# A change to a kernel

A Trainium2 kernel in raw Bass. Each change is traced through the code before it is run; then its result is given, and at the end why.

## The inputs

From the reference program:

~~~python
D_MODEL = 1024
BATCH = 1
SEQ = 512
DEPTH = 1
CHUNK = 64
HEAD_DIM = 64
N_HEADS_A = 8
N_HEADS_B = 8
WIDTH_A = N_HEADS_A * HEAD_DIM
WIDTH_B = N_HEADS_B * HEAD_DIM
Q_BLOCK = 128
LEFT_CHUNKS = 8
BAND_CHUNKS = LEFT_CHUNKS + 1
BAND = BAND_CHUNKS * CHUNK
REL_CLIP = 128
N_REL = 2 * REL_CLIP + 1
D_FF = 2816
EPS = 1e-6
N_MOD = 9
FORGET_BIAS_CENTER = 3.0
NEG_INF = -1e30
IN_SIZES = (WIDTH_A, WIDTH_A, WIDTH_A, N_HEADS_A, WIDTH_B, WIDTH_B, WIDTH_B, D_MODEL, D_MODEL)
IN_COLS = sum(IN_SIZES)
kernel_name = "hybrid_fox_chunkrel_macaron_block"
_drawn_inputs = setup_inputs
def setup_inputs(seed: int = 0) -> dict:
    key = jax.random.key(seed)
    ks = jax.random.split(key, 24)
    nrm = lambda k, shape, s: jax.random.normal(k, shape, jnp.float32) * s
    L, D = DEPTH, D_MODEL
    return {
        "x": nrm(ks[0], (BATCH, SEQ, D), 1.0),
        "c": nrm(ks[1], (BATCH, D), 1.0),
        "ada_w": nrm(ks[2], (L, D, N_MOD * D), 0.5 * D ** -0.5),
        "ada_b": nrm(ks[3], (L, N_MOD * D), 0.02),
        "norm_ffn1": 1.0 + nrm(ks[4], (L, D), 0.05),
        "ffn1_w_gate": nrm(ks[5], (L, D, D_FF), D ** -0.5),
        "ffn1_w_up": nrm(ks[6], (L, D, D_FF), D ** -0.5),
        "ffn1_w_down": nrm(ks[7], (L, D_FF, D), D_FF ** -0.5),
        "norm_mix": 1.0 + nrm(ks[8], (L, D), 0.05),
        "mix_w_in": nrm(ks[9], (L, D, IN_COLS), D ** -0.5),
        "forget_b": FORGET_BIAS_CENTER + nrm(ks[10], (L, N_HEADS_A), 0.1),
        "branch_gate_b": nrm(ks[11], (L, 2 * D), 0.02),
        "rel_bias": nrm(ks[12], (L, N_HEADS_B, N_REL), 0.5),
        "branch_w_a": nrm(ks[13], (L, WIDTH_A, D), WIDTH_A ** -0.5),
        "branch_w_b": nrm(ks[14], (L, WIDTH_B, D), WIDTH_B ** -0.5),
        "mix_w_out": nrm(ks[15], (L, D, D), D ** -0.5),
        "norm_ffn2": 1.0 + nrm(ks[16], (L, D), 0.05),
        "ffn2_w_gate": nrm(ks[17], (L, D, D_FF), D ** -0.5),
        "ffn2_w_up": nrm(ks[18], (L, D, D_FF), D ** -0.5),
        "ffn2_w_down": nrm(ks[19], (L, D_FF, D), D_FF ** -0.5),
        "final_norm": 1.0 + nrm(ks[20], (D,), 0.05),
    }
def setup_inputs(seed=0):
    import zlib
    import numpy as np
    out = dict(_drawn_inputs(seed))
    spreads = {}
    factors = {'ada_b': 4.029,
     'norm_ffn1': 7.643,
     'norm_mix': 8.0,
     'forget_b': 64.0,
     'branch_gate_b': 50.826,
     'rel_bias': 5.314,
     'norm_ffn2': 7.763}
    for name, (base, spread) in spreads.items():
        noise = np.random.default_rng([zlib.crc32(name.encode()), seed]).standard_normal(out[name].shape)
        drawn = base * np.exp(spread * noise) if base else spread * noise
        out[name] = __import__('jax').numpy.asarray(drawn.astype(out[name].dtype))
    for name, factor in factors.items():
        out[name] = (out[name] * factor).astype(out[name].dtype)
    return out
~~~

## The kernel

This version passes the check below. Parts that the changes do not touch are left out, as marked.

~~~python
from contextlib import ExitStack
import concourse.bass as bass
from concourse import mybir
ALU = mybir.AluOpType
ACT = mybir.ActivationFunctionType
F32 = mybir.dt.float32
F32R = mybir.dt.float32r
BF16 = mybir.dt.bfloat16
ds = bass.ds
P = 128
EPS = 1e-6
NEG_INF = -1e30
BIG = 3.0e38
def hybrid_block(nc, x, c, ada_w, ada_b, norm_ffn1, ffn1_w_gate, ffn1_w_up, ffn1_w_down,
# ... lines 15 to 17 left out
    DT = D // P
    TT = SEQ // P
    FF = ffn1_w_gate.shape[2]
    FT = FF // P
# ... lines 22 to 29 left out
    UT = 8
# ... lines 31 to 37 left out
    U_FA = U_DN1 + 3 * DT
    U_MIX = [U_FA + 1, 0]
# ... lines 40 to 64 left out
    ADA0, ADA1, ADA2 = 4, FT // 2 - 1, DT // 2
# ... lines 66 to 71 left out
    N_LAST = ADA2 * AC2 // P
# ... lines 73 to 75 left out
    assert (ADA0 + ADA1) * AC + ADA2 * AC2 == N_MOD * D
    ctx = ExitStack()
    with ctx:
# ... lines 79 to 125 left out
            adac2 = sb("adac2", [P, ADA2, AC2], stack=in_ffn)
# ... lines 127 to 151 left out
            bias = sb("bias", [P, 2, SEQ], stack=in_mix)
# ... lines 153 to 159 left out
        modrows = prm_in[0:ADA1 * AC // P, :]
# ... lines 161 to 179 left out
        mod_d = nc.dram_tensor("mod_d", [1, ADA1 * AC], F32, kind="Internal").ap()
# ... lines 181 to 208 left out
        ada_step = sem("ada_step")
# ... lines 210 to 212 left out
        ada_sum = sem("ada_sum")
# ... lines 214 to 248 left out
        bias_in = sem("bias_in")
# ... lines 250 to 258 left out
        biased = sem("biased")
# ... lines 260 to 293 left out
        HOME = {U_FA - 3: (pair_of(hH, 6), pair_of(hL, 6)), U_FA - 2: (pair_of(hH, 4), pair_of(hL, 4)),
                U_FA + 2: (wH_y[1][:, :], wL_y[1][:, :]), U_FA + 3: (ptH[:, :UT * P], ptL[:, :UT * P]),
# ... lines 296 to 313 left out
        def sp_ffn(sp, w_gate, w_up, w_down, u_gu, u_dn, ada):
# ... lines 315 to 324 left out
            with sp.Fori(0, DT // 2) as i:
                for k in range(6):
                    k0, n = PARTS[k % 3]
                    sp_load(sp, u_dn, 6, i, k, tiles_of(w_down, ds(i * 2 * P + (k // 3) * P, P), n, k0))
                    if ada and k < 2:
                        sp_ada(sp, ADA1, i, k, i * AC2 + (ADA0 + ADA1) * AC, AC2)
# ... lines 331 to 354 left out
        def _(sp):
# ... lines 356 to 379 left out
            sp_load(sp, U_FA, 0, 0, 0, tiles_of(mix_w_in, slice(OFF_F, OFF_F + P)))
# ... lines 381 to 396 left out
        @block.gpsimd
        def _(pool):
            pool.wait_ge(consts_v, 3)
            nc.gpsimd.affine_select(out=ident[:, :], in_=ident[:, :], compare_op=ALU.not_equal, fill=1.0, base=0,
                                    pattern=[[-1, P]], channel_multiplier=1).then_inc(ident_made, 1)
            def first_rows(b):
                pool.wait_ge(adas_in[b][0], 32)
                nc.gpsimd.tensor_scalar(adasp[:, b, :], adas[:, b, 0, :], csilu[:, 0:1], None, ALU.mult).then_inc(adasp_step, 1)
                for k in range(1, ROWS_P):
                    scaled = sqx[:, 0:AC] if k % 2 else sqx[:, AC:]
                    pool.wait_ge(adasp_step, (b * ROWS_P + k) * 2 - 1 - b)
                    nc.gpsimd.tensor_scalar(scaled, adas[:, b, k, :], csilu[:, k:k + 1], None, ALU.mult).then_inc(adasp_step, 1)
                    pool.wait_ge(adasp_step, (b * ROWS_P + k) * 2 - b)
                    nc.gpsimd.tensor_tensor(adasp[:, b, :], scaled, adasp[:, b, :], ALU.add).then_inc(adasp_step, 1)
            def relative_table():
                pool.wait_ge(unit_done, 2)
                pool.dma_start(rel[:, :], rel_bias[0, :, :]).then_inc(rel_in, 16)
                pool.wait_ge(rel_in, 16)
                half = SEQ + P - (N_REL - 1)
                nc.gpsimd.tensor_copy(relx[:, :half], rel[:, N_REL - 1:N_REL].to_broadcast([HB, half])).then_inc(relx_done, 1)
                nc.gpsimd.tensor_copy(relx[:, half:], rel[:, N_REL - 1:0:-1]).then_inc(relx_done, 1)
                pool.wait_ge(relx_done, 2)
                pool.dma_start(relx_d, relx[:, :]).then_inc(relx_out, 16)
                pool.wait_ge(relx_out, 16)
                pool.dma_start(rels_d[:, :, 0:SEQ + 7], bass.AP(relx_d.tensor, P - 7, [[SEQ + P, HB], [-8, 16], [1, SEQ + 7]])
                               ).then_inc(rels_out, 16)
                pool.wait_ge(rels_out, 16)
            def relative_biases(i):
                skewed = bass.AP(rels_d.tensor, 2 * i * 16 * (SEQ + 8) + 7, [[SEQ + 8, 32], [-1, 8], [1, SEQ]])
                pool.dma_start(relb_d[2 * i:2 * i + 2, :, :].rearrange("h (a b) s -> (h a) b s", b=8), skewed).then_inc(relb_out, 16)
            def biases_b(i):
                pool.wait_ge(biased, 8 * i + START)
                pool.dma_start(bias[:, :, :], relb_d.rearrange("h p s -> p h s")[:, 2 * i:2 * i + 2, :]).then_inc(bias_in, 16)
                pool.wait_ge(bias_in, 16 * (i + 1))
                late = bias[:, :, SEQ - P // 2:]
                nc.gpsimd.affine_select(out=late, in_=late, compare_op=ALU.is_ge, fill=NEG_INF, base=-P // 2,
                                        pattern=[[0, 2], [0, P // 2]], channel_multiplier=1).then_inc(bias_masked, 1)
            def biases_a(i):
                if i:
                    pool.wait_ge(biased, 8 * (PAIRS + i) + START)
                for t in T_ORDER:
                    w = P * (t + 1)
                    pool.dma_start(biasA[:, :, T_OFF[t]:T_OFF[t] + w],
                                   negF_d[2 * i:2 * i + 2, 0:w].partition_broadcast(P)).then_inc(biasA_in, 16)
                pool.wait_ge(biasA_in, 16 * TT * (i + 1))
                for t in T_ORDER:
                    own = biasA[:, :, T_OFF[t] + P * t:T_OFF[t] + P * (t + 1)]
                    nc.gpsimd.affine_select(out=own, in_=own, compare_op=ALU.is_ge, fill=NEG_INF, base=0,
                                            pattern=[[0, 2], [-1, P]], channel_multiplier=1).then_inc(biasA_masked, 1)
            pool.wait_ge(ssq_x, TT)
            for n in range(N_NORMS):
                ts = HALF_T[(n - 1) % 2] if n else slice(0, TT)
                pool.wait_ge(ms_done, n + 1)
                nc.gpsimd.tensor_tensor(nrm[:, 1, ts], nrm[:, 0, ts], mhalf[:, ts], ALU.pow).then_inc(pow_done, 1)
                if n == 0:
                    for b in range(ADA0):
                        first_rows(b)
                    pool.wait_ge(pow_done, 1)
                    def row_out(i):
                        pool.wait_ge(mod_done, i + 1 + START)
                        pool.dma_start(mod_d[:, ds(i * AC, AC)], modrow).then_inc(modrow_out, 16)
                    row_out(0)
                    relative_table()
                    for i in range(PAIRS):
                        relative_biases(i)
                        row_out(i + 1)
                    with pool.Fori(PAIRS + 1, ADA1) as i:
                        row_out(i)
                    pool.wait_ge(modrow_out, 16 * ADA1)
                    pool.dma_start(modrows, mod_d.rearrange("a (r n) -> (a r) n", n=P)).then_inc(modrows_in, 16)
                if n == 2:
                    pool.wait_ge(unit_done, U_FA)
                    nc.gpsimd.memset(f32(qL[:, :, :]), 0.0).then_inc(qL_zeroed, 1)
                    pool.wait_ge(relb_out, 16 * PAIRS)
                    biases_b(0)
                    biases_b(1)
                    pool.wait_ge(negF_done, 1)
                    pool.dma_start(negF_d, fgate[:, 5, :]).then_inc(negF_out, 16)
                    pool.wait_ge(negF_out, 16)
                    pool.wait_ge(unit_done, U_FA + 3)
                    biases_a(0)
                    biases_b(2)
                    biases_b(3)
                    for i in range(1, PAIRS):
                        biases_a(i)
        @block.scalar
        def _(act):
            def wait_apart(s, v):
                act.wait_ge(s, v)
            def prep(base, stride, i, k, n=UT):
                u = base + k
                if u >= U_END:
                    return
                s = u % 2
                act.wait_ge(raw_in[s], landed(base, stride, i, k))
                if u >= 2:
                    act.wait_ge(unit_done, u - 1 + i * stride)
                nc.scalar.activation(wH[s][:, :n * P], raw[s][:, :n * P], ACT.Copy).then_inc(hi_done, 1)
            def first_prep(u, units):
                r, h, _, landed_in = first_slot(u if u < N_FIRST else u - N_FIRST)
                act.wait_ge(landed_in, 16 if u < N_FIRST else 32)
                if units:
                    act.wait_ge(unit_done, units)
                nc.scalar.activation(h[:, :], r[:, :], ACT.Copy).then_inc(hi_done, 1)
            def prep_home(u, units):
                act.wait_ge(raw_in[u % 2], landed(u, 0, 0, 0))
                act.wait_ge(unit_done, units)
                nc.scalar.activation(home(u)[0], raw[u % 2][:, :], ACT.Copy).then_inc(hi_done, 1)
            def normed():
                for d in range(DT):
                    if d == 2:
                        for u in (2, 3):
                            first_prep(u, 0)
                    act.wait_ge(tmp_done, d + 1)
                    nc.scalar.activation(hH[:, d, :], tmp[:, d % 2, :], ACT.Identity,
                                         bias=mod[:, M_SH[0] + d:M_SH[0] + d + 1]).then_inc(hH_done, 1)
            def half_high(n, e, tiles):
                for d in tiles:
                    act.wait_ge(tmp_done, (2 * n - 1 + e) * DT + d + 1)
                    nc.scalar.activation(hH[:, d, HALF[e]], tmp[:, d % 2, HALF[e]], ACT.Identity,
                                         bias=mod[:, M_SH[n] + d:M_SH[n] + d + 1]).then_inc(hH_done, 1)
            def half_square(m, d, e, nth):
                act.wait_ge(xh_done[m], nth)
                nc.scalar.activation(tmp[:, d % 2, HALF[e]], xT[:, d, HALF[e]], ACT.Square).then_inc(sqh_done[m], 1)
            def gate_up(n, u0, ada):
                def silu(i, k):
                    act.wait_ge(prod_done[n][k // 2], i + START)
                    act.wait_ge(unit_done, i * 4 + u0 + k + 1)
                    nc.scalar.activation(sg[:, k // 2, :], bank[:, k, :], ACT.Silu).then_inc(silu_done[n][k // 2], 1)
                def hi(i, j):
                    wait_apart(prod_done[n][j], i + 1 + START)
                    nc.scalar.activation(actH[:, ds(i * 2 + j, 1), :], pr[:, j:j + 1, :], ACT.Copy).then_inc(actH_done[n], 1)
                for j in range(2):
                    if ada:
                        first_prep(N_FIRST + j, j + 1)
                    else:
                        prep_home(u0 + N_FIRST + j, u0 + (1, N_FIRST)[j])
                    silu(0, 2 * j)
                for j in range(2):
                    hi(0, j)
                with act.Fori(1, FT // 2) as i:
                    for k in range(4):
                        if ada and k == 3:
                            act.wait_ge(ada_step, i * DT)
                            nc.scalar.activation(adacH[:, :], adac[:, :], ACT.Copy).then_inc(ada_hi, 1)
                        prep(u0, 4, i, k + 2)
                        if k % 2 == 0:
                            silu(i, k)
                        else:
                            hi(i, k // 2)
            def squares(m, j, i):
                act.wait_ge(ssqa_done[m], i * 2 + j + START)
                wait_apart(x_done[m][j], i + 1 + START)
                nc.scalar.activation(tmp[:, j:j + 1, :], xT[:, ds(i * 2 + j, 1), :], ACT.Square).then_inc(sq_done[m], 1)
            def down(n, m, u0):
                def body(i):
                    for k in range(6):
                        prep(u0, 6, i, k + 2, PARTS[(k + 2) % 3][1])
                        if k % 3 == 2:
                            squares(m, k // 3, i)
                            if n == 1:
                                t = ds(i * 2 + k // 3, 1)
                                nc.scalar.activation(xg[:, t, :], xT[:, t, :], ACT.Copy,
                                                     scale=prm[:, ds(i * 2 + (C_NF + k // 3), 1)]).then_inc(xg_done, 1)
                with act.Fori(0, DT // 2 - 1) as i:
                    body(i)
            def last_down(m, u0):
                i, u7 = DT // 2 - 1, u0 + 3 * DT - 3
                prep(u0, 6, i, 2, PARTS[2][1])
                prep_home(u7, u0)
                prep_home(u7 + 1, u0)
                squares(m, 0, i)
                if m == 2:
                    last_scaled(DT - 2, slice(0, SEQ))
                act.wait_ge(raw_in[(u7 + 2) % 2], landed(u7 + 2, 0, 0, 0))
                act.wait_ge(unit_done, u7 - 1)
                nc.scalar.activation(home(u7 + 2)[0][:, :PARTS[2][1] * P], raw[(u7 + 2) % 2][:, :PARTS[2][1] * P],
                                     ACT.Copy).then_inc(hi_done, 1)
                if m == 0:
                    prep_home(U_FA, u7)
                act.wait_ge(ssqa_done[m], DT - 2 + START)
                half_square(m, DT - 1, 0, 1)
            def last_scaled(t, cols):
                nc.scalar.activation(xg[:, t, cols], xT[:, t, cols], ACT.Copy,
                                     scale=prm[:, C_NF + t:C_NF + t + 1]).then_inc(xg_done, 1)
            def to_out():
                for e in range(2):
                    if e:
                        half_square(2, DT - 1, e, e + 1)
                    last_scaled(DT - 1, HALF[e])
                    act.wait_ge(newton, 3 * (N_NORMS - 1 + e))
                    for t in range(e * TT // 2, (e + 1) * TT // 2):
                        act.wait_ge(yt_done[0], t + 1)
                        nc.scalar.activation(y_row(t)[:, :SEQ], bank[:, Y_BANK[0][t], :], ACT.Copy,
                                             scale=nrm[:, 4, t:t + 1]).then_inc(y_ready[0], 1)
                act.wait_ge(y_ready[0], TT)
# ... lines 593 to 607 stand in the diff
                act.wait_ge(yH_ready, DT)
                prep_home(U_OUT + 6, U_OUT)
                prep_home(U_OUT + 7, U_OUT)
                squares(1, 0, i)
                prep_home(U_GU2, U_OUT + 5)
                act.wait_ge(ssqa_done[1], 4 + START)
                half_square(1, 5, 0, 1)
                act.wait_ge(ssqa_done[1], 5 + START)
                half_square(1, 6, 0, 2)
                prep_home(U_GU2 + 1, U_OUT)
                act.wait_ge(ssqh_done, 1)
                half_square(1, 7, 0, 3)
                prep_home(U_GU2 + 2, U_OUT)
                half_square(1, 5, 1, 4)
                half_high(2, 0, range(0, 2))
                half_square(1, 6, 1, 5)
                half_high(2, 0, range(2, 4))
                act.wait_ge(ssqh_done, 3)
                half_square(1, 7, 1, 6)
                prep_home(U_GU2 + 3, U_OUT + 6)
                half_high(2, 0, range(4, DT))
                half_high(2, 1, range(DT))
            def forget_exp():
                act.wait_ge(fa_act, 1)
                nc.scalar.activation(fgate[:, 1, :], fgate[:, 0, :], ACT.Exp, scale=-1.0).then_inc(fa_act, 1)
            def forget_logs():
                act.wait_ge(fa_act, 2)
                nc.scalar.activation(fgate[:, 2, :], fgate[:, 1, :], ACT.Ln, bias=1.0).then_inc(fa_act, 1)
                act.wait_ge(fa_act, 3)
                nc.scalar.activation(fgate[:, 4, :], fgate[:, 2, :], ACT.Exp, scale=-1.0).then_inc(fa_act, 1)
            def pairs(br):
                u0 = U_MIX[br]
                def body(i, first=False):
                    for pp in range(2):
                        g = i * 2 + (4 * br + pp)
                        k0 = 5 * pp
                        made = first and pp == 0
                        for k, dst, sc in ((0, qHH, SCALE), (1, kHL, 1.0)):
                            if not made:
                                prep(u0, 10, i, k0 + k + 2)
                            act.wait_ge(s_done, g * 8 + START)
                            act.wait_ge(unit_done, i * 10 + u0 + k0 + k + 1)
                            for other in range(2 - k):
                                for h in range(2):
                                    nc.scalar.activation(dst[head_rows(h ^ other), h, :], bank[head_rows(h), k, :], ACT.Copy,
                                                         scale=sc).then_inc(qhi, 1)
                        if made:
                            forget_exp()
                            prep(u0, 10, i, k0 + 3)
                        act.wait_ge(unit_done, i * 10 + u0 + k0 + 3)
                        nc.scalar.activation(vT[:, :], bank[:, B_V if made else 0, :], ACT.Copy).then_inc(v_copied, 1)
                        if made:
                            forget_logs()
                        prep(u0, 10, i, k0 + 4)
                        for h in range(2):
                            for n, t in enumerate(T_ORDER):
                                w = P * (t + 1)
                                act.wait_ge(biased, g * 8 + (4 * h + n + 1) + START)
                                nc.scalar.activation(prob[:, h, T_OFF[t]:T_OFF[t] + w], prob[:, h, T_OFF[t]:T_OFF[t] + w],
                                                     ACT.Exp, scale=-1.0, bias=negmax[:, h, t:t + 1],
                                                     accum_out=rowsum[:, h, t:t + 1]).then_inc(exp_done, 1)
                            if h == 0:
                                act.wait_ge(v_turned, g + 1)
                                for e in range(2):
                                    nc.scalar.activation(vHL[:, e, :, head_rows(e)], turned_v(e), ACT.Copy).then_inc(vhi, 1)
                        def gate(n):
                            wait_apart(unit_done, i * 10 + u0 + k0 + 4 + n)
                            col = i * 4 + C_GB + ORDER[br] * DT + 2 * pp + n
                            nc.scalar.activation(gbuf[:, ds(i * 4 + 2 * pp + n, 1), :], bank[:, n:n + 1, :], ACT.Identity,
                                                 bias=prm[:, ds(col, 1)]).then_inc(d_free[n], 1)
                        def turned_hi(h):
# ... lines 679 to 745 left out
            act.wait_ge(unit_done, U_FA + 1)
# ... lines 747 to 762 left out
        def _(dve):
# ... lines 764 to 789 left out
            def ada_row(i):
                dve.wait_ge(ada_sum, i)
# ... lines 792 to 861 left out
            def half_tiles(n, e, d):
                q = 2 * n - 1 + e
                for t in (d, d + 1):
                    scaled(n, q, t, HALF[e], B_BC[e])
                for t in (d, d + 1):
                    low(n, q, t, HALF[e])
            def prep_home(u, n=UT):
                dve.wait_ge(hi_done, u + 1)
                h, l = home(u)
                V.tensor_tensor(l[:, :n * P], raw[u % 2][:, :n * P], f32(h[:, :n * P]), ALU.subtract).then_inc(lo_done, 1)
# ... lines 872 to 914 left out
            def gate_up(n, u0, ada):
# ... lines 916 to 940 left out
                for j in range(2):
                    if ada:
                        first_prep(N_FIRST + j)
                    else:
                        prep_home(u0 + N_FIRST + j)
                    product(0, j)
                for j in range(2):
                    lo(0, j)
                if ada:
                    body(1)
                with dve.Fori(1 + int(ada), FT // 2) as i:
                    body(i)
            def residual(m, j, i, b, u):
                dve.wait_ge(unit_done, u)
                V.scalar_tensor_tensor(out=xT[:, ds(i * 2 + j, 1), :], in0=bank[:, b:b + 1, :],
                                       scalar=gres[:, m, ds(i * 2 + j, 1)], in1=xT[:, ds(i * 2 + j, 1), :],
                                       op0=ALU.mult, op1=ALU.add).then_inc(x_done[m][j], 1)
            def add_squares(m, j, i):
                if isinstance(i, int) and 2 * i + j == DT - 1:
                    return
                dve.wait_ge(sq_done[m], i * 2 + j + 1)
                dve.wait_ge(ssqa_done[m], i * 2 + j + START)
                V.tensor_tensor(ssqa[:, :], ssqa[:, :], tmp[:, j, :], ALU.add).then_inc(ssqa_done[m], 1)
            def down(n, m, u0, ada):
                def columns():
                    c0, c1 = ADA0 * AC // P, (ADA0 + ADA1) * AC // P
                    dve.wait_ge(ada_sum, ADA1 + 1)
                    V.tensor_tensor(mod[:, c0:c1], bank[:, B_ADA, 0:c1 - c0], prm[:, C_AB + c0:C_AB + c1], ALU.add).then_inc(mod_done, 1)
                    dve.wait_ge(mod_done, ADA1 + 1 + START)
                    V.tensor_scalar(gres[:, 0, :], mod[:, M_G[0]:M_G[0] + DT], 0.5, None, ALU.mult).then_inc(cols_done, 1)
                    scale_columns(1, C_NM)
                    V.tensor_copy(gres[:, 1, :], mod[:, M_G[1]:M_G[1] + DT]).then_inc(cols_done, 1)
                    dve.wait_ge(cols_done, 3)
                def body(i):
                    for k in range(6):
                        if ada and isinstance(i, int) and i == 0 and k == 2:
                            columns()
                        if k % 3 == 2:
                            residual(m, k // 3, i, 5 + k // 3, i * 6 + u0 + k + 1)
                        prep(u0, 6, i, k + 2, PARTS[(k + 2) % 3][1])
                        if k % 3 == 2:
                            add_squares(m, k // 3, i)
                        if ada and k in (1, 3):
                            ada_rows(ADA1, i, range(4 * (k // 2), 4 * (k // 2) + 4), AC2, adac2[:, ds(i, 1), :])
                if ada:
                    body(0)
                with dve.Fori(int(ada), DT // 2 - 1) as i:
                    body(i)
            def last_down(m, u0):
                i, u7 = DT // 2 - 1, u0 + 3 * DT - 3
                def ada_half(q):
                    ada_rows(ADA1, i, range(4 * q, 4 * q + 4), AC2, adac2[:, i:i + 1, :])
                prep(u0, 6, i, 2, PARTS[2][1])
                prep_home(u7)
                if m == 0:
                    ada_half(0)
                prep_home(u7 + 1)
                residual(m, 0, i, 5, u7)
                add_squares(m, 0, i)
                prep_home(u7 + 2, PARTS[2][1])
                if m == 0:
                    prep_home(U_FA)
                    ada_half(1)
                half_residual(m, DT - 1, 0, 1, B_DOWN[0])
            def to_out():
                for e in range(2):
                    if e:
                        half_residual(2, DT - 1, e, U_END, B_DOWN[e])
                    mean_squares(N_NORMS - 2 + e, HALF_T[e])
                    rstd(N_NORMS - 2 + e, HALF_T[e])
                    for t in range(e * TT // 2, (e + 1) * TT // 2):
                        dve.wait_ge(yt_done[1], t + 1)
                        V.tensor_scalar(y_row(t)[:, SEQ:], bank[:, Y_BANK[1][t], :], nrm[:, 4, t:t + 1], None,
                                        ALU.mult).then_inc(y_ready[1], 1)
            def to_mix():
                mean_squares(1, HALF_T[0])
                diagonals(1, HALF_T[0])
                prep_home(U_FA + 1)
# ... lines 1019 to 1032 stand in the diff
            def to_ffn():
                i = DT // 2 - 2
                prep_home(U_OUT + 6)
                residual(1, 0, i, 0, U_OUT + 5)
                prep_home(U_OUT + 7)
                add_squares(1, 0, i)
                half_residual(1, 5, 0, 1, B_OUT[0][0])
                half_add(5, 0, 1)
                prep_home(U_GU2)
                half_residual(1, 6, 0, 2, B_OUT[0][1])
                half_add(6, 0, 2)
                half_residual(1, 7, 0, 3, B_OUT[0][2])
                prep_home(U_GU2 + 1)
                mean_squares(3, HALF_T[0])
                prep_home(U_GU2 + 2)
                half_residual(1, 5, 1, U_OUT + 6, B_OUT[1][0])
                diagonals(3, HALF_T[0])
                half_add(5, 1, 4)
                dve.wait_ge(gs_done, 2)
                dve.wait_ge(bc_done, 4)
                half_tiles(2, 0, 0)
                half_residual(1, 6, 1, U_OUT + 7, B_OUT[1][1])
                half_add(6, 1, 5)
                half_tiles(2, 0, 2)
                half_residual(1, 7, 1, U_OUT + 8, B_OUT[1][2])
                prep_home(U_GU2 + 3)
                half_tiles(2, 0, 4)
                mean_squares(4, HALF_T[1])
                half_tiles(2, 0, 6)
                diagonals(4, HALF_T[1])
                dve.wait_ge(bc_done, 5)
                for d in range(0, DT, 2):
                    half_tiles(2, 1, d)
            def forget_sums():
                z = fgate
                dve.wait_ge(fa_act, 2)
                V.tensor_scalar(z[:, 0, :], z[:, 1, :], 1.0, -1.0, ALU.add, ALU.add).then_inc(fa_sem, 1)
                dve.wait_ge(fa_sem, 2)
                V.tensor_tensor(z[:, 5, :], z[:, 1, :], z[:, 0, :], ALU.subtract).then_inc(fa_sem, 1)
                dve.wait_ge(fa_act, 3)
                dve.wait_ge(d_free[0], 3)
                dve.wait_ge(fa_sem, 3)
                V.tensor_tensor(z[:, 0, :], z[:, 2, :], z[:, 3, :], ALU.add).then_inc(fa_sem, 1)
                dve.wait_ge(fa_act, 4)
                V.tensor_tensor(z[:, 5, :], z[:, 5, :], z[:, 4, :], ALU.mult).then_inc(fa_sem, 1)
                dve.wait_ge(fa_sem, 5)
                V.tensor_tensor(z[:, 0, :], z[:, 0, :], z[:, 5, :], ALU.add).then_inc(fa_sem, 1)
                dve.wait_ge(fa_sem, 6)
                V.tensor_tensor_scan(z[:, 5, :], ones[0:HA, 0:1].to_broadcast([HA, SEQ]), z[:, 0, :], 0.0,
                                     ALU.mult, ALU.add).then_inc(negF_done, 1)
            def pairs(br):
                u0 = U_MIX[br]
                def body(i, first=False):
                    for pp in range(2):
                        g = i * 2 + (4 * br + pp)
                        k0 = 5 * pp
                        made = first and pp == 0
                        if made:
                            dve.wait_ge(qL_zeroed, 1)
                        else:
                            prep(u0, 10, i, k0 + 2)
                        for h in range(2):
                            dve.wait_ge(qhi, g * 6 + 4)
                            V.scalar_tensor_tensor(out=qL[head_rows(h), h, :], in0=bank[head_rows(h), 0, :], scalar=SCALE,
                                                   in1=f32(qHH[head_rows(h), h, :]), op0=ALU.mult, op1=ALU.subtract).then_inc(d_free[0], 1)
                        for h in range(2):
                            dve.wait_ge(qhi, g * 6 + 5 + h)
                            V.tensor_tensor(kHL[head_rows(1 - h), h, :], bank[head_rows(h), 1, :], f32(kHL[head_rows(h), h, :]),
                                            ALU.subtract).then_inc(d_free[1], 1)
                        prep(u0, 10, i, k0 + 3)
                        prep(u0, 10, i, k0 + 4)
                        def biased_scores(h):
# ... lines 1105 to 1210 left out
            dve.wait_ge(ada_sum, ADA1 + 2)
            V.tensor_tensor(mod[:, N_MOD * DT - N_LAST:], bank[:, B_LAST, 0:N_LAST],
                            prm[:, C_AB + N_MOD * DT - N_LAST:C_AB + N_MOD * DT], ALU.add).then_inc(mod_done, 1)
            dve.wait_ge(mod_done, ADA1 + 2 + START)
# ... lines 1215 to 1236 left out
        def _(pe):
# ... lines 1238 to 1302 left out
            def part(u, b, tiles, q, e):
                pe.wait_ge(lo_done, u + 1 + FREE)
                wh, wl = home(u)
                for t in tiles:
                    pe.wait_ge(hL_done, q * DT + t + 1)
                    cols = slice(t * P, (t + 1) * P)
                    ins = three(bank[:, b, HALF[e]], (wh[:, cols], wl[:, cols]), (hH[:, t, HALF[e]], hL[:, t, HALF[e]]),
                                t == 0, t == DT - 1)
                return ins
            def half_squares(m, e, q):
                if m != 1:
                    pe.wait_ge(ssqa_done[m], DT - 1 + START)
                else:
                    pe.wait_ge(ssqh_done, 2 * e + 2)
                if e:
                    pe.wait_ge(ms_done, q)
                ts = range(e * TT // 2, (e + 1) * TT // 2)
                for t in ts:
                    T.matmul(bank[:, B_SSQ, t:t + 1], ssqa[:, t * P:(t + 1) * P], ones[:, 0:1], start=t == ts[0], stop=False)
                pe.wait_ge(sqh_done[m], (e + 1) * (1, 3, 1)[m])
                for t in ts:
                    ins = T.matmul(bank[:, B_SSQ, t:t + 1], tmp[:, 1, t * P:(t + 1) * P], ones[:, 0:1], start=False, stop=t == ts[-1])
                ins.then_inc(ssq_ps, 1)
# ... lines 1326 to 1330 left out
            def ada_sums(i):
# ... lines 1332 to 1334 left out
                T.matmul(bank[0:1, B_ADA, :], onesr[:, 0:1], adacL[:, :], start=False, stop=True).then_inc(ada_sum, 1)
            def last_sums(cols):
                pe.wait_ge(ada_step, DT * (ADA1 + ADA2))
                for n in cols:
                    b, e = n // (AC2 // P), n % (AC2 // P)
                    ins = T.matmul(bank[:, B_LAST, n:n + 1], adac2[:, b, e * P:(e + 1) * P], ones[:, 0:1], start=True, stop=True)
                return ins
# ... lines 1342 to 1348 left out
                ins.then_inc(bc_done, 1)
            def gate_up(n, u0, ada):
                def body(i, k0):
                    for k in range(k0, 4):
                        pe.wait_ge((silu_done, prod_done)[k % 2][n][k // 2], i + START)
                        h_unit(i * 4 + u0 + k, (u0 + k) % 2, bank[:, k, :]).then_inc(unit_done, 1)
                    if ada:
                        ada_sums(i)
                if ada:
                    first_units()
                with pe.Fori(1, FT // 2) as i:
                    body(i, 0)
            def down(n, m, u0, ada):
                def body(i):
                    for k in range(6):
                        k0, cnt = PARTS[k % 3]
                        j = k // 3
                        if k % 3 == 0:
                            pe.wait_ge(x_done[m][j], i + START)
                        pe.wait_ge(actL_done[n], k0 + cnt + START)
                        u = i * 6 + u0 + k
                        pe.wait_ge(lo_done, u + 1 + FREE)
                        for q in range(cnt):
                            f = k0 + q
                            ins = three(bank[:, 5 + j, :], tile((u0 + k) % 2, q), (actH[:, f, :], actL[:, f, :]),
                                        f == 0, f == FT - 1)
                        ins.then_inc(unit_done, 1)
                        if ada and isinstance(i, int) and k == 1:
                            pe.wait_ge(modrows_in, 16)
                            pe.wait_ge(mod_done, ADA1 + START)
                            rows = ADA1 * AC // P
                            T.transpose(bank[:, B_ADA, :rows], modrows, ident[:rows, :rows]).then_inc(ada_sum, 1)
                if ada:
                    body(0)
                with pe.Fori(int(ada), DT // 2 - 1) as i:
                    body(i)
            def last_down(m, u0):
                i, u6, u7 = DT // 2 - 1, u0 + 3 * DT - 6, u0 + 3 * DT - 3
                q = (1, 3, N_NORMS - 2)[m]
                pe.wait_ge(x_done[m][0], i + START)
                for k in range(3):
                    k0, cnt = PARTS[k]
                    pe.wait_ge(lo_done, u6 + k + 1 + FREE)
                    for n in range(cnt):
                        ins = three(bank[:, 5, :], tile((u6 + k) % 2, n), (actH[:, k0 + n, :], actL[:, k0 + n, :]),
                                    k0 + n == 0, k0 + n == FT - 1)
                    ins.then_inc(unit_done, 1)
                def some(k, tiles, e, start, stop):
                    wh, wl = home(u7 + k)
                    for n in tiles:
                        f = PARTS[k][0] + n
                        cols = slice(n * P, (n + 1) * P)
                        ins = three(bank[:, B_DOWN[e], HALF[e]], (wh[:, cols], wl[:, cols]), (actH[:, f, HALF[e]], actL[:, f, HALF[e]]),
                                    start and n == tiles[0], stop and n == tiles[-1])
                    return ins
                pe.wait_ge(x_done[m][1], i + START)
                for k in range(3):
                    pe.wait_ge(lo_done, u7 + k + 1 + FREE)
                    ins = some(k, range(PARTS[k][1]), 0, k == 0, k == 2)
                ins.then_inc(half_done[m], 1)
                pe.wait_ge(x_done[m][0], i + 1 + START)
                some(2, range(0, 3), 1, True, False)
                half_squares(m, 0, q)
                some(2, range(3, 6), 1, False, False).then_inc(unit_done, 1)
                if m == 2:
                    for t in range(TT // 2):
                        turned_out(0, t, range(4))
                    for t in range(TT // 2):
                        turned_out(1, t, range(4))
                some(1, range(UT), 1, False, False).then_inc(unit_done, 1)
                if m == 0:
                    half_spread(1, 0)
# ... lines 1421 to 1440 stand in the diff
                for ub in (f, q, k):
                    part(*ub, range(4, DT), 2, 1).then_inc(unit_done, 1)
                pe.wait_ge(lo_done, U_FA + 4 + FREE)
                wh, wl = home(U_FA + 3)
                for t in range(DT):
                    cols = slice(t * P, (t + 1) * P)
                    ins = three(bank[:, B_V, :], (wh[:, cols], wl[:, cols]), (hH[:, t, :], hL[:, t, :]), t == 0, t == DT - 1)
                ins.then_inc(unit_done, 1)
            def to_ffn():
                u4 = U_OUT + 4
                pe.wait_ge(x_done[1][0], 2 + START)
                h_unit(u4, u4 % 2, bank[:, 0, :]).then_inc(unit_done, 1)
                def some(n, tiles, e):
                    wh, wl = home(u4 + 1 + n)
                    for t in tiles:
                        cols = slice(t * P, (t + 1) * P)
                        ins = three(bank[:, B_OUT[e][n], HALF[e]], (wh[:, cols], wl[:, cols]), (hH[:, t, HALF[e]], hL[:, t, HALF[e]]),
                                    t == 0, t == DT - 1)
                    return ins
                pe.wait_ge(x_done[1][1], 2 + START)
                for n in range(3):
                    pe.wait_ge(lo_done, u4 + n + 2 + FREE)
                    some(n, range(DT), 0).then_inc(half_done[1], 1)
                some(0, range(0, 4), 1)
                half_squares(1, 0, 3)
                some(0, range(4, DT), 1).then_inc(unit_done, 1)
                some(1, range(0, 4), 1)
                half_spread(3, 0)
                some(1, range(4, DT), 1).then_inc(unit_done, 1)
                pe.wait_ge(xh_done[1], 4)
                some(2, range(DT), 1).then_inc(unit_done, 1)
                def units(us, tiles, e):
                    for u in us:
                        ins = part(U_GU2 + u, u, tiles, 3 + e, e)
                        if e and tiles[-1] == DT - 1:
                            ins.then_inc(unit_done, 1)
                units((0, 1, 2), (0, 1), 0)
                units((0, 1, 2), (2, 3), 0)
                half_squares(1, 1, 4)
                units((0, 1, 2), (4, 5), 0)
                units((3,), range(0, 6), 0)
                half_spread(4, 1)
                units(range(N_FIRST), (6, 7), 0)
                for t in (0, 2):
                    units(range(N_FIRST), (t, t + 1), 1)
                for u in range(N_FIRST):
                    units((u,), range(4, DT), 1)
            def turned_out(e, t, qs):
                for q in qs:
                    pe.wait_ge(xg_done, 4 * e + q + 1 + (e == 1 and q == 3 and t >= TT // 2))
                    ins = T.transpose(bank[:, Y_BANK[e][t], q * P:(q + 1) * P], xg[:, 4 * e + q, t * P:(t + 1) * P], ident[:, :])
                if q == 3:
                    ins.then_inc(yt_done[e], 1)
            def pairs(br):
                u0 = U_MIX[br]
                def body(i, first=False):
                    for pp in range(2):
                        g = i * 2 + (4 * br + pp)
                        k0 = 5 * pp
                        def unit(k, b, ks=range(DT)):
                            return h_unit(i * 10 + u0 + k0 + k, (u0 + k0 + k) % 2, bank[:, b, :], ks)
                        def flat(hh):
                            return bank[:, S_BANK[hh]:S_BANK[hh] + 3, :].rearrange("p a b -> p (a b)")
                        def scores():
                            for hh in range(2):
                                pe.wait_ge(o_ready[hh], g + START)
                            for t in T_ORDER:
                                w = P * (t + 1)
                                cols = slice(t * P, (t + 1) * P)
                                if made and t == T_ORDER[-1]:
                                    pe.wait_ge(v_copied, 1)
                                for hh in range(2):
# ... lines 1513 to 1629 left out
            half_squares(2, 1, N_NORMS - 1)
# ... lines 1631 to 1656 left out
~~~

## The check

Each version is built for the chip and then run in the instruction-level simulator with its race detector on. The run must end, and the outputs must be finite and agree with the reference within bounds. A version can fail by a data race, a semaphore race, a deadlock, NaN or inf, wrong values, a read of memory that it has not written, or a refusal by the build. The simulator fills memory that was never written with NaN and refuses most reads of bytes that still belong to an earlier tile.

## Change 1, to the kernel above

~~~diff
--- before.py
+++ after.py
@@ -593,15 +593,13 @@
                 act.dma_start(out[0, (TT - 1) * P:, :SEQ], y_row(TT - 1)[:, :SEQ]).then_inc(out_sent, 16)
             def to_mix():
                 prep_home(U_FA + 1, U_FA - 2)
-                half_high(1, 0, range(0, 2))
+                half_high(1, 0, range(0, 4))
                 act.wait_ge(ada_step, DT * (ADA1 + ADA2))
                 prep_home(U_FA + 2, 0)
-                half_high(1, 0, range(2, 4))
                 half_square(0, DT - 1, 1, 2)
                 act.wait_ge(unit_done, U_FA)
-                half_high(1, 0, range(4, 6))
+                half_high(1, 0, range(4, DT))
                 prep_home(U_FA + 3, U_FA)
-                half_high(1, 0, range(6, DT))
                 half_high(1, 1, range(DT))
             def to_ffn():
                 i = DT // 2 - 2
@@ -1019,14 +1017,14 @@
                 dve.wait_ge(gs_done, 1)
                 dve.wait_ge(bc_done, 2)
                 half_tiles(1, 0, 0)
+                half_tiles(1, 0, 2)
                 prep_home(U_FA + 2)
-                half_tiles(1, 0, 2)
                 half_residual(0, DT - 1, 1, U_FA, B_DOWN[1])
                 half_tiles(1, 0, 4)
-                prep_home(U_FA + 3)
                 mean_squares(2, HALF_T[1])
                 half_tiles(1, 0, 6)
                 diagonals(2, HALF_T[1])
+                prep_home(U_FA + 3)
                 dve.wait_ge(bc_done, 3)
                 for d in range(0, DT, 2):
                     half_tiles(1, 1, d)
@@ -1421,20 +1419,17 @@
                 some(0, range(UT), 1, False, True).then_inc(unit_done, 1)
             def to_mix():
                 f, q, k = (U_FA, B_FA), (U_FA + 1, 0), (U_FA + 2, 1)
-                part(*f, (0, 1), 1, 0)
-                last_sums(range(0, 4))
-                part(*q, (0, 1), 1, 0)
-                last_sums(range(4, 12))
-                part(*f, (2, 3), 1, 0)
-                part(*q, (2, 3), 1, 0)
-                half_squares(0, 1, 2)
+                for t in range(0, DT, 2):
+                    part(*f, (t, t + 1), 1, 0)
+                    last_sums(range(2 * t, 2 * t + 2))
+                    part(*q, (t, t + 1), 1, 0)
+                    if t == 2:
+                        half_squares(0, 1, 2)
+                    ins = last_sums(range(2 * t + 2, 2 * t + 4))
+                ins.then_inc(ada_sum, 1)
                 part(*k, range(0, 4), 1, 0)
-                last_sums(range(12, N_LAST)).then_inc(ada_sum, 1)
-                for ub in (f, q, k):
-                    part(*ub, (4, 5), 1, 0)
                 half_spread(2, 1)
-                for ub in (f, q, k):
-                    part(*ub, (6, 7), 1, 0)
+                part(*k, range(4, DT), 1, 0)
                 for t in (0, 2):
                     for ub in (f, q, k):
                         part(*ub, (t, t + 1), 2, 1)
~~~

### Trace

1. The hunks, in order.
- ACT `to_mix`: `half_high(1, 0, ...)` calls regrouped as 0-3 before the `ada_step` wait and 4-7 after `act.wait_ge(unit_done, U_FA)`. `prep_home(U_FA + 3, U_FA)` now follows tile 7. Touches tmp, hH, ptH, hH_done, hi_done.
- DVE `to_mix`: `half_tiles(1, 0, 2)` moves ahead of `prep_home(U_FA + 2)`; `prep_home(U_FA + 3)` moves after `diagonals(2, HALF_T[1])`. Touches tmp, hL, ptL, lo_done.
- PE `to_mix`: a loop over t alternates f and q parts with `last_sums`; `half_squares(0, 1, 2)` sits inside at t == 2; k becomes two runs around `half_spread(2, 1)`. Touches B_FA, banks 0 and 1, B_LAST, B_SSQ, ada_sum, ssq_ps, bc_done.

2. Does the loop cover the `last_sums` columns exactly once? DT = 8, FT = 22, so ADA1 = 10 and ADA2 = 4. The assert `(ADA0 + ADA1) * AC + ADA2 * AC2 == N_MOD * D` gives 14·AC + 4·AC2 = 9216, which AC = AC2 = 512 satisfies; `modrows` then has 40 rows. N_LAST = 4·512/128 = 16. Trips: t=0 takes 0-1 and 2-3; t=2 takes 4-5 and 6-7; t=4 takes 8-9 and 10-11; t=6 takes 12-13 and 14-15. Sixteen columns, no gap. `ins` after the loop is the matmul of column 15, and it carries the only `ada_sum` increment, as the old last one did. The reader's `dve.wait_ge(ada_sum, ADA1 + 2)` still means all columns, since the PSUM page of the Trainium skill says matmuls complete in program order.

3. Do the accumulation groups survive? f runs tiles 0,1 / 2,3 / 4,5 / 6,7 with start at t == 0 and stop at t == 7; q likewise; k runs 0-3, then 4-7. HALF[0] of each bank is complete before any HALF[1] part opens with `part(*ub, (t, t + 1), 2, 1)`. That matters because a first matmul clears the bits of the whole bank on its quadrants, as the Trainium skill's PSUM page states. `last_sums` uses start=True in B_LAST between open f and q groups, but so it did before with both open, and a shared bank would have broken the sums there. B_SSQ's group opens and closes inside one `half_squares` call, with no foreign matmul between its start and stop.

4. Can ACT and DVE block each other in the early tiles? DVE, after bc_done 2 from `half_spread(1, 0)` in `last_down`, runs tiles 0,1 and then 2,3. ACT, after `prep_home(U_FA + 1, U_FA - 2)`, waits tmp_done 9, 10, 11, 12 in turn. DVE needs nothing more from ACT for these than the hH tiles, which ACT produces without an intervening wait. Only then does DVE reach `prep_home(U_FA + 2)` and wait hi_done U_FA + 3, which ACT supplies after the ada_step wait for 14·8 = 112. The last rows for ada_step come from `ada_half(0)` and `ada_half(1)`, earlier in DVE's own queue. Under the old text ACT did that prep between tiles 1 and 2, and DVE did too; both sides moved together.

5. The middle trip. ACT next does `half_square(0, DT - 1, 1, 2)`, waiting xh_done[0] for 2. DVE's `half_residual(0, DT - 1, 1, U_FA, B_DOWN[1])` is next after its prep and waits unit_done U_FA. PE gave that at the end of `last_down`, `some(0, range(UT), 1, False, True).then_inc(unit_done, 1)`, before `to_mix`. So the square is made.

6. Does `half_squares(0, 1, 2)` on PE come in time? Before it, PE needs hL_done 8+4 = 12, from DVE tiles 2,3, and lo_done for U_FA and U_FA + 1, both made by then. It then waits ms_done 2 (`mean_squares(1, ...)` already run) and sqh_done 2 (step 5). DVE meanwhile does tiles 4,5, needing ACT tiles 4,5, which follow the square and unit_done U_FA. `mean_squares(2, ...)` comes next and needs PE's sums. PE at t == 2 waits for nothing DVE does after tiles 2,3 and the residual, so there is no circle.

7. The last trips. PE t=4 wants hL_done 14 and t=6 wants 16. DVE gives 14 before `mean_squares` and 16 right after it; the sums it needs were issued at t=2. ACT's tiles 6,7 now follow 5 directly, without the ptH prep between. After the loop k wants lo_done U_FA + 3, given early. `half_spread(2, 1)` follows, after DVE's `diagonals(2, ...)`; Pool's pow for n = 2 waits only ms_done 3. The moved `prep_home(U_FA + 3)` on DVE waits hi_done U_FA + 4, which ACT makes after tile 7; its raw slot is freed by the U_FA + 1 prep. Then bc_done 3 needs only `half_spread`, which PE reaches without U_FA + 3. PE asks for lo_done U_FA + 4 only at the v unit. The chain ends without a cycle. The body of `half_spread`, `diagonals` and `mean_squares` is left out.

8. Does an earlier hH write hit weights? `pair_of(hH, 6)` is the home of U_FA - 3 and `pair_of(hH, 4)` of U_FA - 2, both read by `last_down`. Tiles 4-7 are all written after `act.wait_ge(unit_done, U_FA)`. On hL, DVE's tiles 4-7 follow the half_residual wait on the same unit. Tiles 2 and 3, which moved forward too, are in neither pair. The ptH and ptL writes only move later, still behind unit_done U_FA.

9. tmp reuse: tile d uses slot d % 2 of HALF[0] while the square uses slot 1 of HALF[1], so the bytes are disjoint. HALF[1] tiles start after bc_done 3, behind PE's read of the square through ssq_ps and `mean_squares`. The wait inside `scaled` is left out, but its sequence of tiles and counts is unchanged.

10. Bank conflicts between DVE reads and moved PE writes: column writes in B_LAST now spread later, beside DVE reads of B_SSQ and B_BC[0]. Old columns 12-15 also followed `half_squares` with no wait on DVE reads, so sharing there would have already collided; the numbers themselves are in left-out lines. Bank 1 for k is first written after `half_squares`, hence after the B_DOWN[1] read, as before.

11. Weighing: no fault was found. The riskiest change is `half_squares` inside the loop against the reordered DVE tiles, and `half_residual(0, DT - 1, 1, U_FA, B_DOWN[1])` standing before `half_tiles(1, 0, 4)` closes it. Remaining doubt lies in unseen waits and bank numbers. The forecast is a pass.

Verdict before the run: it passes the check (chance of passing: 88 in 100).

### Result

The version failed with a data race.

~~~text
RaceCondition: Single-core race (core 0)
WRITE(bias) without proper synchronization with prior op READ(adac2) which is PE instruction #1881, but this WRITE is only synchronized with PE instructions through #1880. The current op is SDMA packets on SWDGE queue 0 (qPoolDynamic) engines 0,1,2,3,4,5,6,7,8,9,10,11,12,13,14,15 (#18 on engine 0).
Prior Instruction I-5074 :  PE Matmult wait:S[ada_step]>=112 out=[dt.float32@bank_set+1542:[[4096, 128], [1, 1]]] in=[dt.float32@ones_set:[[128, 128], [1, 1]], dt.float32@adac2_set+768:[[2048, 128], [1, 128]]] start_tensor_calc=True stop_tensor_calc=True tile_size=(128, 128) tile_position=(0, 0) 
Current Instruction I-681 :  PL DMACopy wait:S[biased]>=1 out=[dt.float32@bias_set:[[1024, 128], [512, 2], [1, 512]]] in=[dt.float32@relb_d_set:[[512, 128], [65536, 2], [1, 512]]] queue=qPoolDynamic mode=Copy oob_is_err=True cce_op=AluOpType.bypass single_packet=False ant_dge_precooked=False  update:S[bias_in]+=16
~~~

## Trying a fix

Pool's DMA of `biases_b(0)` writes `bias` over bytes of `adac2` that PE still reads; no step of the trace considers this reuse. The read is at `adac2` offset 768 = 1·512 + 2·128, so b = 1, e = 2: column 6 of `last_sums`. The DMA's `biased` wait of 1 says nothing about it. Its order behind PE comes through `ms_done` 3, which rests on `half_squares(0, 1, 2)`. Formerly columns 0-11 preceded those sums; now, at t == 2, column 6 is the first matmul after them, and columns 7-15 follow too. `unit_done` U_FA is older still. Pool must wait for the last column, `ada_sum` ADA1 + 2 = 12. Waiting before the `qL` memset covers that write too and keeps the new PE interleaving.

~~~diff
--- before.py
+++ after.py
@@ -467,4 +467,5 @@
                 if n == 2:
                     pool.wait_ge(unit_done, U_FA)
+                    pool.wait_ge(ada_sum, ADA1 + 2)
                     nc.gpsimd.memset(f32(qL[:, :, :]), 0.0).then_inc(qL_zeroed, 1)
                     pool.wait_ge(relb_out, 16 * PAIRS)
~~~

Ten row sums, the transpose and column 15 bring `ada_sum` to 12, all on PE, so the wait orders every `adac2` read before the memset and the bias DMA. The new risk is a circle: PE's last trips need `hL_done` 16, which needs DVE and ACT, and Pool's pow for n = 2 is issued before the wait. `qL_zeroed` is wanted only in `pairs`. A pass is likely; a left-out alias or bank clash remains possible. Chance of passing: 86 in 100.

The patched version passed the check.

The pass confirms that the added order removes the race and that the run ends; the patched version was not run on a chip. It cures the fault and adds more order than shown necessary: the `qL` memset now waits too, on a guess about its bytes. "Pool must wait for the last column" is too strong, since columns 12-15 already followed `half_squares` in the kernel that passed. "`qL_zeroed` is wanted only in `pairs`" holds for printed lines alone. The body of `mean_squares`, which ties `ms_done` 3 to `half_squares(0, 1, 2)`, is left out; the message's "through #1880", one instruction short of the read of column 6, agrees with that order.

## Why change 1 failed

A buffer's new owner must be ordered after its old owner's last read of the bytes that they share. Before the change, `half_squares` stood behind columns 0 to 11, and columns 12 to 15 start at element 1536, likely outside `bias`, since that kernel passed with no printed wait between them and the DMA. `ada_sum` covers all sixteen because matmuls complete in program order (PSUM page). On a chip, without that wait, late columns could read bias data; not run.

The trace in hindsight. Step 1's list of what the PE hunk touches leaves out `adac2`, which `last_sums` reads. Step 2 recounted the columns and their reader but not who next overwrites `adac2`. Step 7 came closest: "Pool's pow for n = 2 waits only ms_done 3". It stopped there, although `biases_b(0)` follows in the same trip, under `if n == 2:`. Step 8 checked reused memory for hH, hL, ptH and ptL only.

Step 10 noted that old columns 12-15 followed `half_squares`, without noting that the change puts 6 to 11 behind it too. The printed `stack=in_ffn` and `stack=in_mix` mark two phases that may share bytes, and Pool's printed waits held none on `ada_sum`. Together these raise the race before a run; the exact overlap needs the unprinted addresses. Step 11 looked there for a deadlock and missed that the moved call also releases Pool.

To carry over. When reads move behind an instruction whose result releases another queue, list every write that queue makes after its wait, including tiles of a later phase's stack, and find the order that puts each one after the moved reads of any bytes they may share.
